# A change to a kernel

A Trainium2 kernel in raw Bass. Each change is traced through the code before it is run; then its result is given, and at the end why.

## The inputs

From the reference program:

~~~python
D_MODEL = 1024
BATCH = 1
SEQ = 1024
DEPTH = 2
GRID_W = 64
CTX_LEN = 256
N_MOD = 6
EPS = 1e-6
ROPE_BASE = 10000.0
QBLK = 128
NEG_INF = -1e30
A_HEADS = 12
A_NOPE = 64
A_ROPE = 32
A_QK = A_NOPE + A_ROPE
A_V = 64
A_Q_LORA = 256
A_KV_LORA = 128
A_IN = A_Q_LORA + A_KV_LORA + A_ROPE
B_GROUPS = 4
B_GDIM = 64
B_WIDTH = B_GROUPS * B_GDIM
EVEN_IN = A_IN + B_WIDTH
EVEN_MIX = A_HEADS * A_V + B_WIDTH
C_HEADS = 12
C_KV_HEADS = 4
C_GROUP = C_HEADS // C_KV_HEADS
C_HDIM = 64
C_WINDOW = 128
C_QW = C_HEADS * C_HDIM
C_KW = C_KV_HEADS * C_HDIM
D_GROUPS = 4
D_GDIM = 64
D_WIDTH = D_GROUPS * D_GDIM
D_WINDOWS = (2, 4, 8, 16)
ODD_IN = C_QW + 2 * C_KW + D_WIDTH
ODD_MIX = C_QW + D_WIDTH
D_FF = 2816
CONV_W = 3
N_EVEN = (DEPTH + 1) // 2
N_ODD = DEPTH // 2
kernel_name = 'hybrid_mla_fnet_swa_pool_dit'
_drawn_inputs = setup_inputs
def setup_inputs(seed: int = 0) -> dict:
    key = jax.random.key(seed)
    ks = iter(jax.random.split(key, 32))
    D = D_MODEL
    def nrm(shape, scale):
        return jax.random.normal(next(ks), shape, jnp.float32) * scale
    def gain(shape):
        return 1.0 + nrm(shape, 0.02)
    return {
        'x': nrm((BATCH, SEQ, D), 1.0),
        'c': nrm((BATCH, D), 1.0),
        'ctx': nrm((BATCH, CTX_LEN, D), 1.0),
        'c_ctx': nrm((D,), 1.0),
        'mod_w': nrm((DEPTH, D, N_MOD * D), 0.5 * D ** -0.5),
        'mod_b': nrm((DEPTH, N_MOD * D), 0.01),
        'norm1_g': gain((DEPTH, D)),
        'norm2_g': gain((DEPTH, D)),
        'mla_w_in': nrm((N_EVEN, D, EVEN_IN), D ** -0.5),
        'mla_cq_g': gain((N_EVEN, A_Q_LORA)),
        'mla_ckv_g': gain((N_EVEN, A_KV_LORA)),
        'mla_w_uq': nrm((N_EVEN, A_Q_LORA, A_HEADS * A_QK), A_Q_LORA ** -0.5),
        'mla_w_ukv': nrm((N_EVEN, A_KV_LORA, A_HEADS * (A_NOPE + A_V)), A_KV_LORA ** -0.5),
        'mla_q_g': gain((N_EVEN, A_QK)),
        'mla_k_g': gain((N_EVEN, A_QK)),
        'fnet_w': nrm((N_EVEN, B_GROUPS, B_GDIM, B_GDIM), B_GDIM ** -0.5),
        'even_w_out': nrm((N_EVEN, EVEN_MIX, D), EVEN_MIX ** -0.5),
        'win_w_in': nrm((N_ODD, D, ODD_IN), D ** -0.5),
        'win_q_g': gain((N_ODD, C_HDIM)),
        'win_k_g': gain((N_ODD, C_HDIM)),
        'win_sink': nrm((N_ODD, C_KV_HEADS, C_GROUP), 0.5),
        'pool_w': nrm((N_ODD, D_GROUPS, D_GDIM, D_GDIM), D_GDIM ** -0.5),
        'pool_scale': 0.5 + nrm((N_ODD, D_WIDTH), 0.1),
        'odd_w_out': nrm((N_ODD, ODD_MIX, D), ODD_MIX ** -0.5),
        'ffn_up': nrm((DEPTH, D, 2 * D_FF), D ** -0.5),
        'ffn_conv_w': nrm((DEPTH, CONV_W, 2 * D_FF), CONV_W ** -0.5),
        'ffn_conv_b': nrm((DEPTH, 2 * D_FF), 0.01),
        'ffn_down': nrm((DEPTH, D_FF, D), D_FF ** -0.5),
    }
def setup_inputs(seed=0):
    import zlib
    import numpy as np
    out = dict(_drawn_inputs(seed))
    spreads = {}
    factors = {'ctx': 3.727,
     'mod_b': 4.363,
     'norm1_g': 8.0,
     'norm2_g': 6.51,
     'mla_cq_g': 8.0,
     'mla_ckv_g': 8.0,
     'mla_q_g': 8.0,
     'mla_k_g': 8.0,
     'win_q_g': 8.0,
     'win_k_g': 8.0,
     'win_sink': 8.0,
     'pool_scale': 4.642,
     'ffn_conv_b': 8.0}
    for name, (base, spread) in spreads.items():
        noise = np.random.default_rng([zlib.crc32(name.encode()), seed]).standard_normal(out[name].shape)
        drawn = base * np.exp(spread * noise) if base else spread * noise
        out[name] = __import__('jax').numpy.asarray(drawn.astype(out[name].dtype))
    for name, factor in factors.items():
        out[name] = (out[name] * factor).astype(out[name].dtype)
    return out
~~~

## The kernel

This version passes the check below. Parts that the changes do not touch are left out, as marked.

~~~python
from contextlib import ExitStack, contextmanager
from itertools import count
import numpy as np
import concourse.bass as bass
from concourse import mybir
F32 = mybir.dt.float32
BF16 = mybir.dt.bfloat16
F32R = mybir.dt.float32r
ALU = mybir.AluOpType
ACT = mybir.ActivationFunctionType
AX_X = mybir.AxisListType.X
ds = bass.ds
P = 128
D = 1024
KT = D // P
SEQ, CTX = 1024, 256
T = SEQ + CTX
GRID_W = 64
# ... lines 19 to 21 left out
BANK = 512
CH = [(0, 512), (512, 1024), (1024, 1280)]
STREAMS = [(0, SEQ, 0), (SEQ, T, 1)]
A_HEADS, A_NOPE, A_ROPE, A_V = 12, 64, 32, 64
A_QK = A_NOPE + A_ROPE
A_SCALE = A_QK ** -0.5
C_HEADS, C_KV, C_HD = 12, 4, 64
C_GROUP = C_HEADS // C_KV
# ... lines 30 to 33 left out
C_IDENT, C_ONES, C_BONES, C_R0, C_R1, C_SEL, C_GE, C_LE, C_COSC, C_SINC = [i * P for i in range(10)]
N_CONST = 10 * P
# ... lines 36 to 64 left out
        row, col = (t // GRID_W).astype(np.float32), (t % GRID_W).astype(np.float32)
# ... lines 66 to 85 left out
    half = np.array([1, 2, 4, 8])
# ... lines 87 to 90 left out
def program(nc, a, out):
    ctx = ExitStack()
    with ctx:
        def sb(name, shape, dt=F32):
            return ctx.enter_context(nc.sbuf_tensor(name, shape, dt))
# ... lines 96 to 103 left out
        X = sb("X", [P, KT, T])
        cst = sb("cst", [P, N_CONST])
# ... lines 106 to 108 left out
        eps = sb("eps", [P, 1])
# ... lines 110 to 113 left out
        PS = ctx.enter_context(nc.psum_tensor("PS", [P, 8 * BANK], F32))
# ... lines 115 to 117 left out
        O_ACC = ARENA - T
        O_SQ = ARENA - 4 * T
# ... lines 120 to 126 left out
        def ps(bank, n, rows=slice(0, P)):
            return PS[rows, bank * BANK:bank * BANK + n]
        ident = cst[:, C_IDENT:C_IDENT + P]
        ones = cst[:, C_ONES:C_ONES + P]
# ... lines 131 to 133 left out
        def mods(norm):
            GROUPS, GW, NBUF = DEPTH * N_MOD * D // (4 * BANK), 4 * BANK, 6
            with ExitStack() as c2:
                def tensor(name, shape, dt=F32):
                    return c2.enter_context(nc.sbuf_tensor("mod_" + name, shape, dt))
# ... lines 139 to 149 left out
                    def load(i):
                        if i >= NBUF:
                            sp.wait_ge(s["used"], i - NBUF + 1)
                        sp.dma_start(W[i % NBUF][:, :], a["mod_w"][i]).then_inc(s[f"w{i % NBUF}"], 16)
# ... lines 154 to 233 left out
        def split_norm(tag, layer, which, n, uh, ul, lnb, tt1):
            chunks = [c for c in CH if c[0] < n]
            streams = [x for x in STREAMS if x[0] < n]
            s = {n_: nc.alloc_semaphore(tag + n_) for n_ in ("sq", "sum", "acc", "ln", "rinv", "t", "uh", "ul")}
            acc = big(O_ACC, T)
            sq = [big(O_SQ + b * T, T) for b in range(2)]
            tt = [acc, tt1]
            class parts:
# ... lines 242 to 250 left out
                def act_apply(act):
# ... lines 252 to 256 left out
                    for k in range(KT):
                        act.wait_ge(s["t"], k + 1)
                        for lo, hi, v in streams:
                            op = act.activation(uh[:, k, lo:hi], tt[k % 2][:, lo:hi], ACT.Identity,
                                                bias=moda(layer, 3 * which, k, v))
# ... lines 262 to 267 left out
                def add(dve, k):
                    dve.wait_ge(s["sq"], k + 1)
                    if k >= 2:
                        dve.wait_ge(s["sum"], k - 1)
                    dve.tensor_tensor(acc[:, :n], acc[:, :n], sq[k % 2][:, :n], ALU.add).then_inc(s["sum"], 1)
                def dve_apply(dve):
# ... lines 274 to 281 left out
                    for k in range(KT):
                        if k >= 2:
                            dve.wait_ge(s["ul"], k - 1)
                        for lo, hi, v in streams:
                            g = gsc[:, (2 * layer + which) * KT + k, v:v + 1]
                            op = dve.scalar_tensor_tensor(out=tt[k % 2][:, lo:hi], in0=X[:, k, lo:hi], scalar=g,
                                                          in1=lnb[:, lo:hi], op0=ALU.mult, op1=ALU.mult)
                        op.then_inc(s["t"], 1)
                        if k:
# ... lines 291 to 297 stand in the diff
                if after or n == 0:
                    yield range(n)
                else:
                    with eng.Fori(0, n) as i:
                        yield [i]
            W = [big(woff + b * D, KT, P) for b in range(2)]
            Wh = [place(tag + f"wh{b}", woff + (2 + b) * D, KT, P) for b in range(2)]
# ... lines 305 to 319 stand in the diff
                        act.wait_ge(s[f"w{b}"], 16 * i + 16)
                        act.wait_ge(s[f"mm{b}"], i)
                        act.activation(Wh[b][:, :, :], W[b], ACT.Copy).then_inc(s[f"high{b}"], 1)
                    high(0, 0)
# ... lines 324 to 360 left out
                def _(dve):
                    def low(b, i):
# ... lines 363 to 365 left out
                    def store(b, i):
                        dve.wait_ge(s[f"mm{b}"], i + 1)
                        take(dve, 2 * i + b, PS[:, 3 * b * BANK:3 * b * BANK + tokens[b]])\
                            .then_inc(s[f"taken{b}"], 1)
                    low(0, 0)
                    if norm:
                        norm.dve_apply(dve)
                    if source is not None:
                        for k in range(KT):
# ... lines 375 to 380 stand in the diff
                    with each(dve, tiles // 2 - 1) as trips:
                        for i in trips:
                            low(1, i)
# ... lines 384 to 395 left out
            def take(dve, m, y):
                for lo, hi, v in [x for x in STREAMS if x[0] < tokens]:
                    xs = X[:, ds(m, 1), lo:hi].rearrange("p o n -> p (o n)")
                    op = dve.scalar_tensor_tensor(out=xs, in0=y[:, lo:hi], scalar=moda(layer, which, m, v), in1=xs,
                                                  op0=ALU.mult, op1=ALU.add)
                return op
# ... lines 402 to 406 left out
        def ffn(layer, n, norm, after=None):
# ... lines 408 to 411 left out
            with ExitStack() as c2:
# ... lines 413 to 421 left out
                W = [buf(KT, P) for b in range(2)]
# ... lines 423 to 440 left out
                def at_least(eng, name, value):
                    if not (isinstance(value, int) and value <= 0):
                        eng.wait_ge(s[name], value)
# ... lines 444 to 452 left out
                def _(sp):
                    def load(g, place):
                        t_, kind = PLACES[place % 4]
                        g = g + place // 4
                        at_least(sp, "lo", 4 * g + place % 4 - 1)
                        sp.dma_start(W[place % 2][:, :, :], a["w_up"][layer][ds(kind * FT + 2 * g + t_, 1)]
                                     .rearrange("o p (k n) -> (o p) k n", k=KT)).then_inc(s[f"w{place % 2}"], 16)
# ... lines 460 to 509 left out
                def _(act):
# ... lines 511 to 516 left out
                    def centre(g, place):
# ... lines 518 to 522 left out
                        act.activation((cg, cv)[kind][:, :], psv(UPB[kind]), ACT.Identity,
                                       scale=cw[:, ds(f, 1), 1], bias=cw[:, ds(f, 1), 3]).then_inc(s["cen"], 1)
# ... lines 525 to 561 left out
                def _(dve):
                    def low(g, place):
# ... lines 564 to 597 left out
                    def add(g, outs=by_width, after=None):
                        at_least(dve, "acc", NO * g)
                        for r, (m, c) in enumerate(outs):
                            lo, hi = chunks[c]
                            dve.wait_ge(s["y"], NO * g + r + 1)
                            dve.scalar_tensor_tensor(out=X[:, m, lo:hi], in0=ps(DNB[r % 2], hi - lo),
                                                     scalar=moda(layer, 5, m, 0 if lo < SEQ else 1), in1=X[:, m, lo:hi],
                                                     op0=ALU.mult, op1=ALU.add).then_inc(s["acc"], 1)
                            if after and c == len(chunks) - 1 and m >= 2:
                                after.add(dve, m - 1)
                        if after:
                            after.add(dve, KT - 1)
# ... lines 610 to 628 left out
        O_MIX = KT * T
        O_H = O_MIX + KT * T
# ... lines 631 to 634 left out
        U = big(0, KT, T)
        MIX = big(O_MIX, KT, T)
        H = big(O_H, 6, T)
        def copy_take(dst, tokens):
# ... lines 639 to 645 stand in the diff
            o = O_A
            def take(*shape):
                nonlocal o
                v = big(o, *shape)
                o += int(np.prod(shape))
                return v
            sq = take(2, T)
            lnb = take(T)
# ... lines 654 to 663 left out
            DC = take(2, 2, CTX)
            assert o <= O_MIX + 6 * T
            COS, SIN, NYQ = slice(0, HALF), slice(HALF, 2 * HALF), slice(2 * HALF, 2 * HALF + 1)
# ... lines 667 to 673 stand in the diff
                def _(sp):
                    sp.dma_start(DF, a["dft"]).then_inc(s["df"], 16)
                    sp.dma_start(ALT[0:1, :], a["alt"]).then_inc(s["df"], 16)
                    sp.dma_start(wv, a["w_v0"]).then_inc(s["w"], 16)
                    sp.dma_start(DC, a["dftc"].rearrange("t p s n -> p t s n")).then_inc(s["dc"], 16)
# ... lines 679 to 685 stand in the diff
                    n = 0
                    for i, (tiles, width, _) in enumerate(parts):
                        for t_ in tiles:
                            if n >= 2:
                                act.wait_ge(s["acc"], n - 1)
                            act.activation(sq[:, n % 2, :], H[:, t_, :], ACT.Square).then_inc(s["sq"], 1)
# ... lines 692 to 695 left out
                        act.activation(lnb, PS[:, 3 * i * BANK:3 * i * BANK + T], ACT.Ln, bias=eps[:, 0:1],
                                       scale=1.0 / width).then_inc(s["ln"], 1)
# ... lines 698 to 785 left out
                        dve.tensor_copy(E[:, p, 0:1], h[:, 0:1]).then_inc(s["eo"], 1)
# ... lines 787 to 790 left out
                    dve.tensor_copy(FW, ps(6, 4 * P).rearrange("p (x y) -> p x y", x=2)).then_inc(s["fwc"], 1)
# ... lines 792 to 820 left out
        def heads0():
            o = O_A
            def take(*shape):
                nonlocal o
                v = big(o, *shape)
                o += int(np.prod(shape))
# ... lines 827 to 835 stand in the diff
            sk = take(T)
            t1 = take(BANK)
# ... lines 838 to 871 stand in the diff
                    def load(p, b):
                        sp.dma_start(wq[b], a["wqk0"][ds(p, 1)].rearrange("o p n -> (o p) n")).then_inc(s[f"w{b}"], 16)
                    load(0, 0)
                    load(1, 1)
                    with sp.Fori(0, 5) as i:
                        sp.wait_ge(s["raw"], 12 * i + 6)
                        load(2 * i + 2, 0)
                        sp.wait_ge(s["raw"], 12 * i + 12)
                        load(2 * i + 3, 1)
                @block.gpsimd
                def _(pool):
                    pool.memset(sk[0:64, :], 0.0).then_inc(s["zero"], 1)
                    pool.wait_ge(s["zero"], 1)
# ... lines 885 to 949 stand in the diff
                                           raw[w % 2][0:A_QK, :hi - lo], start=True, stop=True)
                        mm.then_inc(s["nt"], 1)
                    def step(kind, n, p, b, use):
                        if kind == "prep":
                            if n < 6:
                                project(p, b, use, n)
                            if n:
# ... lines 957 to 968 stand in the diff
                                          kb[0:A_QK, SEQ:T], start=True, stop=True).then_inc(s["mx"], 1)
                        if kind == "row":
                            pe.wait_ge(s["mn"], p + 1)
                            for n in range(10):
                                mm = pe.matmul(ps(RB + n // 4, BANK, slice(96, 97))[:, (n % 4) * P:(n % 4 + 1) * P],
                                               mcb[:, n:n + 1], identb[:, :], start=True, stop=True)
                            mm.then_inc(s["mrow"], 1)
                    def head(h, b, use, prep, before):
                        for u in range(NU):
                            if u + 1 < NU:
# ... lines 979 to 989 stand in the diff
                        pe.wait_ge(s["kr"], 1)
                        pe.wait_ge(s["zero"], 1)
                        mm = pe.matmul(ps(RB + c, hi - lo, slice(0, A_QK)), rot0[:, 1, :], sk[0:A_QK, lo:hi],
                                       start=True, stop=True)
                    mm.then_inc(s["krm"], 1)
# ... lines 995 to 1008 stand in the diff
                        lo, hi = CH[w % 3]
                        n = hi - lo
# ... lines 1011 to 1038 stand in the diff
                            if n < 6:
                                project(p, n)
                            if n:
# ... lines 1042 to 1077 stand in the diff
                    act.wait_ge(s["krt"], 1)
# ... lines 1079 to 1086 stand in the diff
                        head(2 * i + 2, 0, True, True)
                    head(LAST, 1, False, True)
                    inverse_sum(LAST)
                @block.vector
# ... lines 1091 to 1104 stand in the diff
                                .then_inc(s["out"], 1)
                            return
                        x = raw[w % 2][0:96, :n]
                        if w == 5:
                            dve.wait_ge(s["rinv"], 6 * p + w + 1)
                            dve.scalar_tensor_tensor(out=qa[b][0:96, lo:hi], in0=x, scalar=g, in1=norm_,
                                                     op0=ALU.mult, op1=ALU.mult).then_inc(s["out"], 1)
# ... lines 1112 to 1126 left out
                    def step(kind, n, p, b):
# ... lines 1128 to 1144 left out
                    dve.scalar_tensor_tensor(out=kx[64:96, :], in0=sk[64:96, :], scalar=sml[64:96, W_G0 + 1:W_G0 + 2],
                                             in1=rope[64:96, 0, :], op0=ALU.mult, op1=ALU.mult).then_inc(s["krt"], 1)
                    dve.wait_ge(s["krm"], 1)
                    T_ = PS[64:96, RB * BANK:RB * BANK + T]
                    dve.tensor_tensor(T_, T_, rope[64:96, 1, :], ALU.mult).then_inc(s["krp"], 1)
                    dve.wait_ge(s["krt"], 1)
# ... lines 1151 to 1167 stand in the diff
        latents_and_fourier()
        heads0()
        recycle()
# ... lines 1171 to 1177 stand in the diff
        PAD = 8
        ZW = SEQ + 2 * PAD
# ... lines 1180 to 1182 left out
        ffn(0, T, norm0, after=norm10)
# ... lines 1184 to 1266 left out
        def heads1():
            free = [[KT * SEQ, O_QK1], [O_Z, ARENA]]
            def take(*shape):
                n = int(np.prod(shape))
                part = next(f for f in free if f[1] - f[0] >= n)
                part[0] += n
                return big(part[0] - n, *shape)
            qa = [[take(SEQ) for _ in range(C_GROUP)] for _ in range(2)]
            ka = [take(T) for _ in range(2)]
            pr = [take(BANK) for _ in range(2)]
            sq = [take(BANK) for _ in range(2)]
            t1 = take(BANK)
            lnb = take(BANK)
            rope = take(2, T)
            qb = [take(SEQ // 2).bitcast(BF16) for _ in range(C_GROUP)]
            kb = take(T // 2).bitcast(BF16)
# ... lines 1283 to 1286 left out
            lnr = take(SEQ)
            SB, TB, RB, NB = 4, 5, 6, 7
            WIN = [(max(t - 1, 0), min(t + 2, 8)) for t in range(8)]
            units = [(8, 0, 4), (8, 4, 8), (9, 0, 4), (9, 4, 8)] + [(t, *WIN[t]) for t in range(8)]
            NU = len(units)
# ... lines 1292 to 1312 left out
                def at_least(eng, name, value):
                    if value > 0:
                        eng.wait_ge(s[name], value)
# ... lines 1316 to 1372 left out
                    def pv(g, j, u):
                        kt, q0, q1 = units[u]
                        U_ = NU * (C_GROUP * g + j) + u
                        pe.wait_ge(s["P"], U_ + 1)
                        if u < 2:
                            at_least(pe, "o", 2 * (C_GROUP * g + j) - 1 + u)
                        for c in range(2):
                            lo, hi = max(q0, 4 * c), min(q1, 4 * c + 4)
                            if lo < hi:
                                mm = pe.matmul(ps(2 + c, BANK, slice(0, 65))[:, (lo - 4 * c) * P:(hi - 4 * c) * P],
                                               V1[:, kt, g, :], pr[u % 2][:, (lo - q0) * P:(hi - q0) * P],
                                               start=(kt == 8), stop=(kt == (4 if c == 0 else 7)))
                        mm.then_inc(s["PV"], 1)
                    def spread(idx, G):
                        nonlocal spreads
                        at_least(pe, "out", NW * G + min(max(idx - 1, 0), NW))
                        at_least(pe, "mr", C_GROUP * G + rows_before(idx))
                        pe.wait_ge(s["o"], 2 * spreads + 2)
                        pe.wait_ge(s["es"], spreads + 1)
                        for c in range(2):
                            mm = pe.matmul(ps(SB + c, BANK, slice(0, 64)), cst[0:97, C_SEL:C_SEL + 64],
                                           o97[0:97, c * BANK:(c + 1) * BANK], start=True, stop=True)
                        mm.then_inc(s["bc"], 1)
                        spreads += 1
# ... lines 1397 to 1463 left out
                            act.activation(ps(NB, m), lnb[:, :m], ACT.Exp, scale=-0.5).then_inc(s["rinv"], 1)
# ... lines 1465 to 1475 left out
                        act.activation(pr[u % 2][:, :n], ps(u % 2, n), ACT.Exp, scale=C_SCALE).then_inc(s["P"], 1)
# ... lines 1477 to 1593 left out
    def tiles(m, width=P):
# ... lines 1595 to 1655 left out
~~~

## The check

Each version is built for the chip and then run in the instruction-level simulator with its race detector on. The run must end, and the outputs must be finite and agree with the reference within bounds. A version can fail by a data race, a semaphore race, a deadlock, NaN or inf, wrong values, a read of memory that it has not written, or a refusal by the build. The simulator fills memory that was never written with NaN and refuses most reads of bytes that still belong to an earlier tile.

## Change 1, to the kernel above

~~~diff
--- before.py
+++ after.py
@@ -291,7 +291,7 @@
                             rest(k - 1)
                     rest(KT - 1)
             return parts
-        def linear(tag, w, rhs, tiles, tokens, woff, take, source=None, norm=None, after=None):
+        def linear(tag, w, rhs, tiles, tokens, woff, take, source=None, norm=None, after=None, reload=False):
             rh, rl = rhs
             @contextmanager
             def each(eng, n):
@@ -305,15 +305,22 @@
             Wl = [place(tag + f"wl{b}", woff + (4 + b) * D, KT, P) for b in range(2)]
             with ExitStack() as c2:
                 s = {n: sem(tag + n) for n in
-                     ("srch", "srcl") + tuple(f"{n}{b}" for n in ("w", "high", "low", "mm", "taken") for b in range(2))}
+                     ("srch", "srcl", "x") + tuple(f"{n}{b}" for n in ("w", "high", "low", "mm", "taken") for b in range(2))}
                 block = c2.enter_context(nc.Block())
                 @block.sync
                 def _(sp):
-                    with sp.Fori(0, tiles // 2) as i:
-                        for b in range(2):
-                            sp.wait_ge(s[f"low{b}"], i)
-                            sp.dma_start(W[b], w[ds(2 * i + b, 1)].rearrange("o p (k n) -> (o p) k n", k=KT))\
-                                .then_inc(s[f"w{b}"], 16)
+                    def load(i, b):
+                        sp.dma_start(W[b], w[ds(2 * i + b, 1)].rearrange("o p (k n) -> (o p) k n", k=KT))\
+                            .then_inc(s[f"w{b}"], 16)
+                    load(0, 0)
+                    load(0, 1)
+                    if reload:
+                        sp.dma_start(X[:, :, :], a["xT"]).then_inc(s["x"], 16)
+                    if tiles > 2:
+                        with sp.Fori(1, tiles // 2) as i:
+                            for b in range(2):
+                                sp.wait_ge(s[f"low{b}"], i)
+                                load(i, b)
                 @block.scalar
                 def _(act):
                     def high(b, i):
@@ -375,6 +382,8 @@
                             dve.wait_ge(s["srch"], k + 1)
                             dve.tensor_tensor(rl[:, k, :], source[:, k, :], rh[:, k, :].bitcast(F32), ALU.subtract)\
                                 .then_inc(s["srcl"], 1)
+                    if reload:
+                        dve.wait_ge(s["x"], 16)
                     def add(m):
                         if after and m >= 1:
                             after.add(dve, m)
@@ -639,7 +648,7 @@
             def take(dve, m, y):
                 return dve.tensor_copy(dst[:, ds(m, 1), :tokens].rearrange("p o n -> p (o n)"), y)
             return take
-        V0 = U[:, :, :].rearrange("p k n -> p (k n)")[:, 0:10 * A_HEADS * 65]\
+        V0 = U[:, :, :].rearrange("p k n -> p (k n)")[:, 0:10 * A_HEADS * 64]\
             .rearrange("p (t h d) -> p t h d", t=10, h=A_HEADS)
         def latents_and_fourier():
             HALF = SEQ // 2
@@ -667,7 +676,7 @@
             parts = [((0, 1), 256, W_CQG), ((2,), 128, W_CKVG)]
             with ExitStack() as c2:
                 s = {n: sem("lf_" + n) for n in
-                     ("w", "df", "dc", "sq", "acc", "ln", "rinv", "u", "v", "vc", "one", "zero", "eo", "fw", "fwc",
+                     ("w", "df", "dc", "sq", "acc", "ln", "rinv", "u", "v", "vc", "zero", "eo", "fw", "fwc",
                       "ab", "abc", "y", "sbc", "yc")}
                 block = c2.enter_context(nc.Block())
                 @block.sync
@@ -679,7 +688,6 @@
                 @block.gpsimd
                 def _(pool):
                     pool.memset(O[:, :, 0:1], 0.0).then_inc(s["zero"], 1)
-                    pool.memset(V0[:, :, :, 64], 1.0).then_inc(s["one"], 1)
                 @block.scalar
                 def _(act):
                     act.preload_act_table_set("natural_log_exp_and_others")
@@ -827,9 +835,11 @@
                 return v
             qa = [take(T) for _ in range(2)]
             ka = [take(T) for _ in range(2)]
-            vs = [take(10, 65) for _ in range(2)]
+            vs = [take(10, 64) for _ in range(2)]
             wq = [take(256) for _ in range(2)]
-            pr = [take(BANK) for _ in range(2)]
+            Xf = X[:, :, :].rearrange("p k n -> p (k n)")
+            acc = [Xf[:, n * T:(n + 1) * T] for n in range(2)]
+            pr = [Xf[:, 2 * T + n * 2 * BANK:2 * T + (n + 1) * 2 * BANK] for n in range(3)]
             raw = [take(BANK) for _ in range(2)]
             sq = [take(BANK) for _ in range(2)]
             kx = take(T)
@@ -838,34 +848,40 @@
             lnb = take(BANK)
             mc = take(26)
             mcb = take(6).bitcast(BF16)
-            o65 = take(T)
+            osb = take(BANK + P)
             rope = H[:, 4:6, :]
             lnr = H[:, 3, :]
             Uf = U[:, :, :].rearrange("p k n -> p (k n)")
             qb = Uf[:, 7800:7800 + T // 2].bitcast(BF16)
             kb = Uf[:, 7800 + T // 2:7800 + T].bitcast(BF16)
-            NU = 22
-            units = [(kt, c) for kt in range(10) for c in (0, 1)] + [(8, 2), (9, 2)]
+            NU = 11
+            NA = NU - 1
             NM = 26
             LAST = A_HEADS - 1
-            RB, NB, TB = 5, 6, 7
+            NS = 21
+            OB, RB, TB = 3, 4, 6
+            NB = [5, 7]
+            PB = [RB, TB, RB, TB, RB, RB]
+            CO, CS = TB * BANK + CTX, TB * BANK + CTX + P
             with ExitStack() as c2:
                 s = {n: sem("h0_" + n) for n in
                      ("tab", "w0", "w1", "one", "zero", "kr", "krc", "krt", "krm", "krp", "krs", "S", "P", "PV", "raw", "rawc",
                       "sq", "nt", "ln", "rinv", "t1", "ts", "ta", "out", "cast", "vs", "mx", "mc", "mn", "mrow",
-                      "mr", "o", "bc", "lnr", "rs", "fin")}
+                      "mr", "o", "bc", "lnr", "rs", "fin", "ad")}
                 block = c2.enter_context(nc.Block())
                 def at_least(eng, name, value):
                     if not (isinstance(value, int) and value <= 0):
                         eng.wait_ge(s[name], value)
-                def step_of(u):
-                    if 3 <= u <= 9:
-                        return "prep", u - 3
-                    if 10 <= u <= 18:
-                        return "max", u - 10
-                    if u == 19:
-                        return "row", 0
-                    return None, 0
+                def steps_at(v):
+                    if 2 <= v <= 8:
+                        return [("prep", v - 2)]
+                    if 9 <= v <= 16:
+                        return [("max", v - 9)]
+                    return {17: [("max", 8)], 18: [("row", 0)]}.get(v, [])
+                def steps_of(u):
+                    return steps_at(2 * u) + steps_at(2 * u + 1)
+                def before_buffer(h, u):
+                    return (h, u - 3) if u >= 3 else (h - 1, (9, 10, 8)[u])
                 @block.sync
                 def _(sp):
                     sp.dma_start(rope[0:A_QK], a["rope0"]).then_inc(s["tab"], 16)
@@ -885,65 +901,110 @@
                     for b in range(2):
                         pool.memset(ka[b][96:97, :], 1.0).then_inc(s["one"], 1)
                     pool.wait_ge(s["one"], 2)
-                    for p in range(A_HEADS):
-                        b = p % 2
-                        at_least(pool, "cast", 6 * p)
+                    def values(p):
                         at_least(pool, "PV", NU * (p - 1))
-                        pool.tensor_copy(vs[b], V0[:, :, p, :]).then_inc(s["vs"], 1)
-                        at_least(pool, "mx", NM * p)
-                        for w in range(6):
-                            lo, hi = CH[w % 3]
-                            src, dst = (ka[b], kb) if w < 3 else (qa[b], qb)
-                            pool.wait_ge(s["out"], 6 * p + w + 1)
-                            if w == 0:
-                                pool.wait_ge(s["vs"], p + 1)
-                            pool.tensor_copy(dst[0:A_QK, lo:hi], src[0:A_QK, lo:hi]).then_inc(s["cast"], 1)
+                        pool.tensor_copy(vs[p % 2], V0[:, :, p, :]).then_inc(s["vs"], 1)
+                    def cast(p, w):
+                        lo, hi = CH[w % 3]
+                        src, dst = (ka[p % 2], kb) if w < 3 else (qa[p % 2], qb)
+                        if w == 0:
+                            at_least(pool, "mx", NM * p)
+                        pool.wait_ge(s["out"], 6 * p + w + 1)
+                        pool.tensor_copy(dst[0:A_QK, lo:hi], src[0:A_QK, lo:hi]).then_inc(s["cast"], 1)
+                    def add(h, u):
+                        ac, p = acc[h % 2], pr[u % 3]
+                        pool.wait_ge(s["P"], NS * h + min(2 * u + 2, NS))
+                        if u == 1:
+                            at_least(pool, "bc", h - 1)
+                            op = pool.tensor_tensor(ac[:, 0:SEQ], pr[0][:, :], p[:, :], ALU.add)
+                        elif u < 10:
+                            pool.wait_ge(s["ad"], NA * h + u - 1)
+                            op = pool.tensor_tensor(ac[:, 0:SEQ], ac[:, 0:SEQ], p[:, :], ALU.add)
+                        else:
+                            op = pool.tensor_tensor(ac[:, SEQ:T], p[:, 0:CTX], p[:, CTX:2 * CTX], ALU.add)
+                        op.then_inc(s["ad"], 1)
+                    values(0)
+                    for w in range(6):
+                        cast(0, w)
+                    for h in range(A_HEADS):
+                        for u in range(1, NU):
+                            if h < LAST and u == 2:
+                                values(h + 1)
+                            if h < LAST:
+                                for w in {3: (0,), 4: (1, 2), 5: (3, 4), 6: (5,)}.get(u, ()):
+                                    cast(h + 1, w)
+                            add(h, u)
                 @block.tensor
                 def _(pe):
                     def qk(h, b, u):
-                        kt, c = units[u]
-                        lo, hi = CH[c]
-                        at_least(pe, "P", NU * h + u - 1)
-                        if u == 0:
-                            pe.wait_ge(s["mr"], h + 1)
-                        pe.matmul(ps(u % 2, hi - lo), ka[b][0:97, kt * P:(kt + 1) * P], qa[b][0:97, lo:hi],
-                                  start=True, stop=True).then_inc(s["S"], 1)
+                        for n in range(2):
+                            i = 2 * u + n
+                            if u < 10:
+                                at_least(pe, "P", NS * h + i - 2)
+                                if u == 0:
+                                    pe.wait_ge(s["mr"], 2 * h + n + 1)
+                                mm = pe.matmul(ps(i % 3, BANK), ka[b][0:97, u * P:(u + 1) * P],
+                                               qa[b][0:97, n * BANK:(n + 1) * BANK], start=True, stop=True)
+                                mm.then_inc(s["S"], 1)
+                            else:
+                                if n == 0:
+                                    at_least(pe, "P", NS * h + i - 2)
+                                mm = pe.matmul(ps(2, BANK)[:, n * CTX:(n + 1) * CTX],
+                                               ka[b][0:97, (8 + n) * P:(9 + n) * P], qa[b][0:97, SEQ:T],
+                                               start=True, stop=True)
+                                if n == 1:
+                                    mm.then_inc(s["S"], 1)
                     def pv(h, b, u):
-                        kt, c = units[u]
-                        lo, hi = CH[c]
-                        pe.wait_ge(s["P"], NU * h + u + 1)
+                        pe.wait_ge(s["P"], NS * h + min(2 * u + 2, NS))
                         if u == 0:
                             pe.wait_ge(s["vs"], h + 1)
-                        if u in (0, 1, 20):
-                            at_least(pe, "o", 3 * h - 2 + c)
-                        pe.matmul(ps(2 + c, hi - lo, slice(0, 65)), vs[b][:, kt, :], pr[u % 2][:, :hi - lo],
-                                  start=(kt == (8 if c == 2 else 0)), stop=(kt == 9)).then_inc(s["PV"], 1)
-                    def spread(h):
-                        pe.wait_ge(s["o"], 3 * h + 3)
-                        for n, (lo, hi) in enumerate(CH):
-                            mm = pe.matmul(ps(RB + n, hi - lo, slice(0, 64)), cst[0:65, C_SEL:C_SEL + 64],
-                                           o65[0:65, lo:hi], start=True, stop=True)
+                            at_least(pe, "o", 2 * h - 1)
+                        p = pr[u % 3]
+                        if u < 10:
+                            for c in range(2):
+                                mm = pe.matmul(ps(OB, BANK, slice(64 * c, 64 * c + 64)), vs[b][:, u, :],
+                                               p[:, c * BANK:(c + 1) * BANK], start=(u == 0), stop=(u == 9))
+                        else:
+                            for t_ in range(2):
+                                for c in range(2):
+                                    mm = pe.matmul(PS[64 * c:64 * c + 64, CO:CO + P], vs[b][:, 8 + t_, :],
+                                                   p[:, t_ * CTX + c * P:t_ * CTX + (c + 1) * P],
+                                                   start=(t_ == 0), stop=(t_ == 1))
+                        mm.then_inc(s["PV"], 1)
+                    def spread(h, b):
+                        pe.wait_ge(s["ad"], NA * h + NA)
+                        ac = acc[b]
+                        for c in range(2):
+                            pe.matmul(ps(TB + 1, BANK, slice(64 * c, 64 * c + 64)), ones[:, 0:64],
+                                      ac[:, c * BANK:(c + 1) * BANK], start=True, stop=True)
+                        pe.wait_ge(s["o"], 2 * h + 2)
+                        for c in range(2):
+                            mm = pe.matmul(PS[64 * c:64 * c + 64, CS:CS + P], ones[:, 0:64],
+                                           ac[:, SEQ + c * P:SEQ + (c + 1) * P], start=True, stop=True)
                         mm.then_inc(s["bc"], 1)
                     def project(p, b, use, w):
                         lo, hi = CH[w % 3]
                         if w == 0:
                             pe.wait_ge(s[f"w{b}"], 16 * use + 16)
+                            at_least(pe, "sq", 6 * p)
+                        elif w == 1:
                             at_least(pe, "fin", p - 1)
-                        at_least(pe, "sq", 6 * p + w)
+                        else:
+                            pe.wait_ge(s["sq"], 6 * p + (w - 1 if w < 5 else w))
                         if w < 3:
-                            mm = pe.matmul(ps(RB, hi - lo, slice(0, 64)), wq[b][:, 192:256], H[:, 2, lo:hi],
+                            mm = pe.matmul(ps(PB[w], hi - lo, slice(0, 64)), wq[b][:, 192:256], H[:, 2, lo:hi],
                                            start=True, stop=True)
                         else:
                             for k in range(2):
-                                mm = pe.matmul(ps(RB, hi - lo, slice(0, A_QK)), wq[b][:, 96 * k:96 * k + 96],
+                                mm = pe.matmul(ps(PB[w], hi - lo, slice(0, A_QK)), wq[b][:, 96 * k:96 * k + 96],
                                                H[:, k, lo:hi], start=(k == 0), stop=(k == 1))
                         mm.then_inc(s["raw"], 1)
                     def squares(p, w):
                         lo, hi = CH[w % 3]
                         pe.wait_ge(s["sq"], 6 * p + w + 1)
-                        at_least(pe, "out", 6 * p + w)
+                        at_least(pe, "out", 6 * p + (w if w == 4 else w - 1))
                         src = sk[0:A_QK, lo:hi] if w < 3 else sq[w % 2][0:A_QK, :hi - lo]
-                        mm = pe.matmul(ps(NB, hi - lo, slice(0, A_QK)), ones[0:A_QK, 0:A_QK], src,
+                        mm = pe.matmul(ps(NB[w % 2], hi - lo, slice(0, A_QK)), ones[0:A_QK, 0:A_QK], src,
                                        start=True, stop=True)
                         if 3 <= w < 5:
                             mm = pe.matmul(ps(TB, hi - lo, slice(0, A_QK)), rot0[:, 0, :],
@@ -957,12 +1018,13 @@
                                 squares(p, n - 1)
                         if kind == "max" and n < 8:
                             if n == 0:
-                                pe.wait_ge(s["cast"], 6 * p + 6)
+                                pe.wait_ge(s["cast"], 6 * p + 5)
                             for c, (lo, hi) in enumerate(CH):
                                 at_least(pe, "mc", NM * p + max(3 * n + c - 2, 0))
                                 pe.matmul(ps(RB + c, hi - lo), qb[0:A_QK, n * P:(n + 1) * P],
                                           kb[0:A_QK, lo:hi], start=True, stop=True).then_inc(s["mx"], 1)
                         if kind == "max" and n == 8:
+                            pe.wait_ge(s["cast"], 6 * p + 6)
                             for c in range(2):
                                 pe.wait_ge(s["mc"], NM * p + 3 * n + c - 2)
                                 pe.matmul(ps(RB + c, CTX), qb[0:A_QK, SEQ + c * P:SEQ + (c + 1) * P],
@@ -979,11 +1041,13 @@
                                 qk(h, b, u + 1)
                             elif prep:
                                 qk(h + 1, 1 - b, 0)
-                            if u == 1 and before:
-                                spread(h - 1)
-                            if prep:
-                                step(*step_of(u), h + 1, 1 - b, use)
-                            pv(h, b, u)
+                            if u == 0 and before:
+                                spread(h - 1, 1 - b)
+                            for v in (2 * u, 2 * u + 1):
+                                if v % 2:
+                                    pv(h, b, u)
+                                for one in steps_at(v) if prep else []:
+                                    step(*one, h + 1, 1 - b, use)
                     pe.wait_ge(s["tab"], 16)
                     pe.wait_ge(s["one"], 2)
                     for c, (lo, hi) in enumerate(CH):
@@ -995,14 +1059,16 @@
                     pe.wait_ge(s["krc"], 1)
                     pe.wait_ge(s["krs"], 1)
                     for u in range(NU):
-                        step(*step_of(u), 0, 0, 0)
+                        for one in steps_of(u):
+                            step(*one, 0, 0, 0)
                     qk(0, 0, 0)
                     head(0, 0, 0, True, False)
                     with pe.Fori(0, 5) as i:
                         head(2 * i + 1, 1, i + 1, True, True)
                         head(2 * i + 2, 0, i + 1, True, True)
                     head(LAST, 1, 0, False, True)
-                    spread(LAST)
+                    pe.wait_ge(s["fin"], LAST)
+                    spread(LAST, 1)
                 @block.scalar
                 def _(act):
                     def project(p, w):
@@ -1011,28 +1077,28 @@
                         act.wait_ge(s["raw"], 6 * p + w + 1)
                         if w < 3:
                             at_least(act, "out", 6 * p)
-                            act.activation(kx[0:64, lo:hi], ps(RB, n, slice(0, 64)), ACT.Copy,
+                            act.activation(kx[0:64, lo:hi], ps(PB[w], n, slice(0, 64)), ACT.Copy,
                                            scale=sml[0:64, W_G0 + 1:W_G0 + 2]).then_inc(s["rawc"], 1)
-                            act.activation(sk[0:64, lo:hi], ps(RB, n, slice(0, 64)), ACT.Square).then_inc(s["sq"], 1)
+                            act.activation(sk[0:64, lo:hi], ps(PB[w], n, slice(0, 64)), ACT.Square).then_inc(s["sq"], 1)
                         else:
                             at_least(act, "nt", 6 * p + w - 1)
                             if w == 3:
                                 at_least(act, "out", 6 * p)
                             if w == 5:
                                 act.wait_ge(s["t1"], 2 * p + 1)
-                            act.activation(raw[w % 2][0:96, :n], ps(RB, n, slice(0, 96)), ACT.Copy)\
+                            act.activation(raw[w % 2][0:96, :n], ps(PB[w], n, slice(0, 96)), ACT.Copy)\
                                 .then_inc(s["rawc"], 1)
-                            act.activation(sq[w % 2][0:96, :n], ps(RB, n, slice(0, 96)), ACT.Square)\
+                            act.activation(sq[w % 2][0:96, :n], ps(PB[w], n, slice(0, 96)), ACT.Square)\
                                 .then_inc(s["sq"], 1)
                     def inverse(p, w):
                         lo, hi = CH[w % 3]
                         n = hi - lo
                         act.wait_ge(s["nt"], 6 * p + w + 1)
                         at_least(act, "rinv", 6 * p + w)
-                        act.activation(lnb[0:96, :n], ps(NB, n, slice(0, 96)), ACT.Ln, bias=eps[0:96, 0:1],
+                        act.activation(lnb[0:96, :n], ps(NB[w % 2], n, slice(0, 96)), ACT.Ln, bias=eps[0:96, 0:1],
                                        scale=1.0 / A_QK).then_inc(s["ln"], 1)
                         act.wait_ge(s["ln"], 6 * p + w + 1)
-                        act.activation(ps(NB, n, slice(0, 96)), lnb[0:96, :n], ACT.Exp, scale=-0.5)\
+                        act.activation(ps(NB[w % 2], n, slice(0, 96)), lnb[0:96, :n], ACT.Exp, scale=-0.5)\
                             .then_inc(s["rinv"], 1)
                     def step(kind, n, p, b):
                         if kind == "prep":
@@ -1042,36 +1108,39 @@
                                 inverse(p, n - 1)
                         if kind == "row":
                             act.wait_ge(s["mrow"], p + 1)
-                            act.activation(qa[b][96:97, :], PS[96:97, RB * BANK:RB * BANK + T], ACT.Copy)\
-                                .then_inc(s["mr"], 1)
-                    def exps(h, u):
-                        lo, hi = CH[units[u][1]]
-                        act.wait_ge(s["S"], NU * h + u + 1)
-                        at_least(act, "PV", NU * h + u - 1)
-                        act.activation(pr[u % 2][:, :hi - lo], ps(u % 2, hi - lo), ACT.Exp, scale=A_SCALE)\
-                            .then_inc(s["P"], 1)
+                            for lo, hi in ((0, BANK), (BANK, T)):
+                                act.activation(qa[b][96:97, lo:hi], PS[96:97, RB * BANK + lo:RB * BANK + hi], ACT.Copy)\
+                                    .then_inc(s["mr"], 1)
+                    def exps(h, b, u):
+                        hb, ub = before_buffer(h, u)
+                        at_least(act, "PV", NU * hb + ub + 1)
+                        at_least(act, "ad", NA * hb + max(ub, 1))
+                        for i in ((2 * u, 2 * u + 1) if u < 10 else (2 * u,)):
+                            act.wait_ge(s["S"], NS * h + i + 1)
+                            act.activation(pr[u % 3][:, i % 2 * BANK:i % 2 * BANK + BANK], ps(i % 3, BANK), ACT.Exp,
+                                           scale=A_SCALE).then_inc(s["P"], 1)
                     def inverse_sum(h):
                         act.wait_ge(s["bc"], h + 1)
                         at_least(act, "rs", h)
-                        r = PS[0:64, RB * BANK:RB * BANK + T]
-                        act.activation(lnr[0:64, :], r, ACT.Ln).then_inc(s["lnr"], 1)
+                        r = PS[:, CS:CS + P + BANK]
+                        act.activation(lnr[:, 0:BANK + P], r, ACT.Ln).then_inc(s["lnr"], 1)
                         act.wait_ge(s["lnr"], h + 1)
-                        act.activation(r, lnr[0:64, :], ACT.Exp, scale=-1.0).then_inc(s["rs"], 1)
+                        act.activation(r, lnr[:, 0:BANK + P], ACT.Exp, scale=-1.0).then_inc(s["rs"], 1)
                     def head(h, b, prep, before):
                         for u in range(NU):
                             if u + 1 < NU:
-                                exps(h, u + 1)
+                                exps(h, b, u + 1)
                             elif prep:
-                                exps(h + 1, 0)
-                            if u == 1 and before:
+                                exps(h + 1, 1 - b, 0)
+                            if u == 0 and before:
                                 inverse_sum(h - 1)
                             if prep:
-                                step(*step_of(u), h + 1, 1 - b)
+                                for one in steps_of(u):
+                                    step(*one, h + 1, 1 - b)
                         act.wait_ge(s["PV"], NU * h + NU)
                         at_least(act, "fin", h)
-                        for c, (lo, hi) in enumerate(CH):
-                            act.activation(o65[0:65, lo:hi], ps(2 + c, hi - lo, slice(0, 65)), ACT.Copy)\
-                                .then_inc(s["o"], 1)
+                        act.activation(osb[:, 0:BANK], ps(OB, BANK), ACT.Copy).then_inc(s["o"], 1)
+                        act.activation(osb[:, BANK:BANK + P], PS[:, CO:CO + P], ACT.Copy).then_inc(s["o"], 1)
                     act.wait_ge(s["zero"], 1)
                     act.activation(sk[64:96, :], H[0:32, 3, :], ACT.Copy).then_inc(s["kr"], 1)
                     act.wait_ge(s["krm"], 1)
@@ -1079,8 +1148,9 @@
                     act.activation(sk[64:96, :], H[0:32, 3, :], ACT.Square).then_inc(s["krs"], 1)
                     act.wait_ge(s["krs"], 1)
                     for u in range(NU):
-                        step(*step_of(u), 0, 0)
-                    exps(0, 0)
+                        for one in steps_of(u):
+                            step(*one, 0, 0)
+                    exps(0, 0, 0)
                     head(0, 0, True, False)
                     with act.Fori(0, 5) as i:
                         head(2 * i + 1, 1, True, True)
@@ -1091,14 +1161,18 @@
                 def _(dve):
                     def finish(h, tile, half):
                         dve.wait_ge(s["rs"], h + 1)
-                        dve.tensor_tensor(MIX[64 * half:64 * half + 64, ds(tile, 1), :].rearrange("p o n -> p (o n)"),
-                                          o65[0:64, :], PS[0:64, RB * BANK:RB * BANK + T], ALU.mult)\
-                            .then_inc(s["fin"], 1)
+                        for n, (lo, w) in enumerate(((0, BANK), (BANK, BANK), (SEQ, P), (SEQ + P, P))):
+                            rows_, at = slice(64 * (n % 2), 64 * (n % 2) + 64), BANK * (n // 2)
+                            sums = CS + (0 if n // 2 else P)
+                            op = dve.tensor_tensor(
+                                MIX[64 * half:64 * half + 64, ds(tile, 1), lo:lo + w].rearrange("p o n -> p (o n)"),
+                                osb[rows_, at:at + w], PS[rows_, sums:sums + w], ALU.mult)
+                        op.then_inc(s["fin"], 1)
                     def unit(p, b, w):
                         lo, hi = CH[w % 3]
                         n = hi - lo
                         g = sml[0:96, W_G0:W_G0 + 1]
-                        norm_ = ps(NB, n, slice(0, 96))
+                        norm_ = ps(NB[w % 2], n, slice(0, 96))
                         if w < 3:
                             dve.wait_ge(s["rinv"], 6 * p + w + 1)
                             dve.tensor_tensor(ka[b][0:96, lo:hi], kx[0:96, lo:hi], norm_, ALU.mult)\
@@ -1151,17 +1225,17 @@
                     dve.wait_ge(s["krp"], 1)
                     dve.tensor_tensor(kx[64:96, :], kx[64:96, :], T_, ALU.add).then_inc(s["krc"], 1)
                     dve.wait_ge(s["krc"], 1)
-                    for u in range(NU):
-                        step(*step_of(u), 0, 0)
-                    for u in range(NU):
-                        step(*step_of(u), 1, 1)
+                    def steps(p, b):
+                        for u in range(NU):
+                            for one in steps_of(u):
+                                step(*one, p, b)
+                    steps(0, 0)
+                    steps(1, 1)
                     with dve.Fori(0, 5) as i:
                         finish(2 * i, i, 0)
-                        for u in range(NU):
-                            step(*step_of(u), 2 * i + 2, 0)
+                        steps(2 * i + 2, 0)
                         finish(2 * i + 1, i, 1)
-                        for u in range(NU):
-                            step(*step_of(u), 2 * i + 3, 1)
+                        steps(2 * i + 3, 1)
                     finish(10, 5, 0)
                     finish(LAST, 5, 1)
         linear("in0_", a["w_in0"], u0, 6, (T, T), O_A + 2 * T, copy_take(H, T), norm=norm00)
@@ -1171,7 +1245,7 @@
         halves = place("mix0h", 0, KT, T), place("mix0l", O_H, KT, T)
         norm0 = ffn_norm(0, T)
         linear("out0_", a["w_out0"], halves, KT, (T, T), O_H + KT * T, residual(0, 2, T), source=MIX,
-               after=norm0)
+               after=norm0, reload=True)
         O_QK1 = 2 * KT * T
         O_V1 = O_QK1 + KT * T
         O_Z = O_V1 + 10 * C_KV * 65
~~~

### Trace

1. The diff, hunk by hunk.
 - `linear`: new `reload`, semaphore "x"; `sp` loads pair 0 outside the loop, then optionally refills `X`; the DVE waits "x".
 - `V0`: 65 to 64 columns per head; "one" and its memset go from the "lf_" block.
 - `heads0` storage: `vs` 64 wide; `acc` (2 x 1280) and `pr` (3 x 1024) move into `X`; `osb` is 640 wide.
 - Banks: S in 0 to 2, O in 3, RB=4, TB=6, NB=[5,7], PB=[4,6,4,6,4,4]; CO = bank 6 columns 256..383, CS = bank 6 columns 384..511, then bank 7.
 - Pool: casts interleaved with adds, new "ad". PE: paired `qk`, 64-row `pv`, `spread` with `ones`. ACT: `exps` over three buffers, "mr" twice per head. DVE: four-part `finish`. `out0_` sets `reload=True`.

2. `linear` loads. `Fori(1, tiles // 2)` waits `low{b}` >= i before `load(i, b)`. With six tiles i is 1, 2: W[b] is refilled after i lows. Three loads per buffer still answer `16 * i + 16`. This closes.

3. Is `X` right after heads0 has scribbled on it? The printed code first changes X in the layer-0 residual of `out0_`, whose DVE instructions stand after `dve.wait_ge(s["x"], 16)`. The refill is therefore the original input. The shape of `a["xT"]` and the setup load are left out. `pr` ends at 2560+3072=5632, below 10240.

4. `V0`: 10\*12\*64=7680, below the `qb` start of 7800. `vs` and `V0[:, :, p, :]` agree at 64. The copies that fill V0 are left out; all later reads lie in 64 columns.

5. Score banks. Head h has NS=21 slices, i=0..20, bank i%3. i=0 waits P >= 21h-2; the last user of bank 0 was i=18 of head h-1, which is P 21(h-1)+19=21h-2. i=1 needs 21h-1, i=2 needs 21h (its predecessor is i=20), i=3 needs 21h+1: all equal to `NS * h + i - 2`. u=10 makes two disjoint 256-column products in bank 2 and one S increment. ACT then reads 512 columns. Closed.

6. `pr` reuse. `exps(h, 3)` waits PV 11h+1 and ad 10h+1; the first add reads both pr[0] and pr[1]. `exps(h, 4)` needs PV 11h+2, ad 10h+1. For a next head, u=0,1,2 follow u=9,10,8 of the old one, which are buffers 0,1,2. For h=0 the values are at most 0 and no wait is issued. Closed.

7. `acc`. u=1 waits bc >= h-1, so `spread(h-2)` has read that buffer. u=2..9 wait ad 10h+u-1; u=10 writes columns 1024..1279 only. `spread(h)` waits 10h+10. Each sum covers ten key tiles, and two for context queries. Closed.

8. Do the Pool casts deadlock against adds? At u=3 Pool wants `out` for w=0 of h+1 while ad is 10h+2. ACT produces that inverse at v=3, its u=1, after `exps(h, 2)`, which needs only old-head ad. u=4 wants w=1,2 (v=4,5, ACT u=2); u=5 wants w=3,4 (v=6,7, ACT u=3, after `exps(h, 4)`, ad 10h+1); u=6 wants w=5 (v=8, ACT u=4, after `exps(h, 5)`, ad 10h+2). PE at v=9 needs five casts; Pool needs add(h,4), hence P 10 from ACT u=3. No cycle. The wait "fin" p-1 before w=1 needs finish(h-1), from `spread(h-1)` and `inverse_sum` at u=0, both earlier. Closed.

9. Projection and norm banks. w=2 in bank 4 waits sq 6p+1, w=3 in bank 6 waits 6p+2, w=4 waits 6p+3, w=5 waits 6p+5. Squares alternate banks 5 and 7: w=0 waits out 6p-1 (old w=4), w=1 6p, w=5 6p+4 (w=3). Rotation w=4 in bank 6 waits out 6p+4. Max uses 4, 5, 6 after five casts, so bank 5 (w=4) is free, and `squares(p, 5)` waited sq 6p+6 for bank 4; bank 7 may still be in use by w=5 and is not touched. The ninth max step waits all six casts before it reads the last qb part. Closed.

10. Does `pv` u=10 meet the row read in bank 6, partition 96? PE issues `qk(h + 1, 1 - b, 0)` first, whose waits reach mr 2(h+1)+2. The row is read by then. The DVE's max reads ended before "mn". Closed.

11. Output copies and sums. `pv` u=0 waits o 2h-1, the bank 3 copy of head h-1. `spread` writes bank 7 first, then waits o 2h+2 before bank 6, so ACT's CO copy is over. The last bank 7 reader, w=5, was covered by the sixth cast. `osb` is rewritten after fin >= h. Bits: c=0 and c=1 occupy different quadrants, so neither `start` clears the other's group; the Trainium skill's PSUM page makes the zero region bank x written quadrants.

12. `finish` mapping. CS+P = 3584 = bank 7. Parts 0 and 1 use rows 0..63 and 64..127 of columns 0..511 with bank 7, giving queries 0..511 and 512..1023; parts 2 and 3 use osb 512..639 with CS, giving 1024..1151 and 1152..1279. Each has one PSUM input. All rows of `lnr` used are written by the Ln before the Exp.

13. The last head. With no prep, PE has no "fin" wait before `pv(11, 10)`. Can it write CO in bank 6 while the DVE's `finish(10)` reads CS there? ACT's `inverse_sum(10)` precedes `exps(11, 2)`, so ACT is ordered. The DVE is not: no wait of PE, ACT or Pool before that product needs fin 11. The bytes differ (256..383 against 384..511), but the bank and quadrants are the same, and the Trainium skill's PSUM page counts simultaneous accesses of that kind as a collision. In time, finish(10) follows rs near the start of head 11, and the product comes some nine key tiles of matmuls and exponentials later; four short DVE operations fit well inside that. Overlapping bytes are protected: `pe.wait_ge(s["fin"], LAST)` stands before `spread(LAST)`. The step remains a bank-level weakness, harmful only if the detector judges banks by ordering alone.

14. Legality and space: the outputs of `pv`, `spread` and `finish` start at partitions 0 or 64 with 64 rows; Pool touches only SBUF; `vs`, `pr`, `osb` all shrink the arena part. Semaphore totals cannot be formed from the printed lines; one name is dropped and a few added.

15. Weighing: values, waits and buffer turns all close. The riskiest access is the bank 6 context product in the last head; it overlaps no bytes and is far away in time. The expectation is a pass, with a bank conflict as the main alternative.

Verdict before the run: it passes the check (chance of passing: 70 in 100).

### Result

The version failed with a data race.

~~~text
PsumBankConflict: PSUM bank conflict (core 0): PE WRITE(PS) and the earlier DVE READ(PS) both use PSUM bank 6, partitions 0-31, and nothing orders them: the earlier instruction is DVE instruction #618 and engine PE is only synchronized with DVE instructions through #615.
Prior Instruction I-4143 : DVE TensorTensor out=[dt.float32@part6_545_set+7424:[[10240, 64], [1, 128]]] in=[dt.float32@part40_1200_set+512:[[640, 64], [1, 128]], dt.float32@PS_set+3456:[[4096, 64], [1, 128]]] op=AluOpType.mult 
Current Instruction I-2794 :  PE Matmult wait:S[h0_P]>=252 out=[dt.float32@PS_set+3328:[[4096, 64], [1, 128]]] in=[dt.float32@X_set+3584:[[10240, 128], [1, 128]], dt.float32@part27_1187_set+512:[[640, 128], [1, 64]]] start_tensor_calc=True stop_tensor_calc=False tile_size=(128, 64) tile_position=(0, 0) 
~~~

## Trying a fix

Step 13 found this fault. PE I-2794, waiting `h0_P` >= 252 and writing column 3328, is `pv(11, 10)`; DVE #618, reading column 3456, is the third part of `finish(10)`. PE knows only #615, so "fin" 11 must be waited for before the product.

~~~diff
--- before.py
+++ after.py
@@ -1044,4 +1044,6 @@
                             if u == 0 and before:
                                 spread(h - 1, 1 - b)
+                            if u == NU - 1 and not prep:
+                                pe.wait_ge(s["fin"], LAST)
                             for v in (2 * u, 2 * u + 1):
                                 if v % 2:
@@ -1068,5 +1070,4 @@
                         head(2 * i + 2, 0, i + 1, True, True)
                     head(LAST, 1, 0, False, True)
-                    pe.wait_ge(s["fin"], LAST)
                     spread(LAST, 1)
                 @block.scalar
~~~

Eleven "fin" increments end with `finish(10)`, which needs only `spread(10)` and `inverse_sum(10)` from the start of head 11, so the earlier wait cannot form a cycle. It still precedes `spread(LAST, 1)`. Heads with prep already wait "fin" in `project`. No semaphore or space is added. What remains is the untested tail: the last `finish`, the refill of `X` and the left-out shape of its source. A pass is likely. Chance of passing: 84 in 100.

The patched version passed the check.

The run confirms that waiting for "fin" 11 before the context product orders the pair, and that the untested tail passes; the patched version was not run on a chip. The patch cures the fault and gives up only the freedom of that product to overlap `finish(10)`. The wait could also stand right after `spread(h - 1, 1 - b)` in head 11, but would hold more work. "Heads with prep already wait": head 0 does not, as its value is 0 and no `finish` precedes it.

## Why change 1 failed

The message gives the rule that decides the case: two engines that use one PSUM bank and quadrant must be ordered, whether or not they touch the same bytes. In heads 1 to 10 the wait `at_least(pe, "fin", p - 1)` in `project`, run for the next head, supplied that order. Head 11 has `prep` False, so it runs no `project` and has no such wait before its context product.

On a chip, the Trainium skill's PSUM page says such accesses at one time raise an error and mostly corrupt reads. Whether these two would overlap, ten key tiles apart, is not run.

The trace in hindsight. Step 13 reached the exact pair and then dismissed it. It stated that no wait before the product "needs fin 11", but then argued that "four short DVE operations fit well inside that". It let distance in time stand in for an order, and left open whether the detector "judges banks by ordering alone". The run shows that it does report an unordered pair on disjoint bytes, and the bank-and-quadrant rule that step 13 itself cites had already made the byte distance irrelevant. Setting `for one in steps_at(v) if prep else []:` beside `at_least(pe, "fin", p - 1)` shows that the wait disappears with the last head.

Step 15 repeated the error by ranking the finding below a pass because it "overlaps no bytes and is far away in time". The patched version passed with only the "fin" wait moved earlier, so no second fault stood behind the first in this check.

To carry over. When a PSUM bank is split between two engines' uses, look for a semaphore wait ordering each pair per bank and quadrant, also in a peeled last iteration that drops the steps carrying the wait. An unordered pair counts as a fault in a race-detector check, however far apart in time.
